# A change to a kernel

A Trainium2 kernel in Tile. Each change is traced through the code before it is run; then its result is given, and at the end why.

## The inputs

From the reference program:

~~~python
D_MODEL = 1024
BATCH = 1
SEQ = 256
DEPTH = 2
CTX_LEN = 256
GRID_W = 64
EPS = 1e-6
N_BRANCH = 4
BRANCH_W = 512
Q_BLOCK = 128
ROPE_BASE = 10000.0
MLA_HEADS = 8
MLA_NOPE = 64
MLA_ROPE = 32
MLA_V = 64
MLA_Q_RANK = 256
MLA_KV_RANK = 128
NA_HEADS = 8
NA_HEAD_DIM = 64
NA_WIN_R = 8
NA_WIN_C = 16
HY_WIDTH = 512
HY_ORDER = 2
HY_SHORT = 3
HY_EMB = 33
HY_FFN = 64
HY_TARGET = 1e-2
HY_FAST_DECAY_PCT = 0.3
HY_SLOW_DECAY_PCT = 1.5
GLA_HEADS = 4
GLA_DK = 64
GLA_DV = 128
GLA_GATE_RANK = 16
GLA_TAU = 16.0
GLA_CHUNK = 64
IN_TOTAL = (MLA_Q_RANK + MLA_KV_RANK + MLA_ROPE + MLA_HEADS * MLA_V
            + 4 * NA_HEADS * NA_HEAD_DIM + (HY_ORDER + 2) * HY_WIDTH
            + 2 * GLA_HEADS * GLA_DK + 2 * GLA_HEADS * GLA_DV + 2 * GLA_GATE_RANK
            + N_BRANCH * D_MODEL)
Z_NAMES = ('mla_z', 'na_z', 'hy_z', 'gla_z')
kernel_name = 'hybrid_parallel_mla_na_hyena_gla'
~~~

The reference program's inputs, by name, type and shape:

~~~text
x: float32 [1, 256, 1024]
c: float32 [1, 1024]
ctx: float32 [1, 256, 1024]
c_ctx: float32 [1024]
ada_w: float32 [2, 1024, 3072]
ada_b: float32 [2, 3072]
pre_g: float32 [2, 1024]
post_g: float32 [2, 1024]
w_in: float32 [2, 1024, 10688]
mla_q_norm: float32 [2, 256]
mla_w_uq: float32 [2, 256, 768]
mla_kv_norm: float32 [2, 128]
mla_w_ukv: float32 [2, 128, 1024]
na_rpb: float32 [2, 8, 15, 31]
hy_conv_w: float32 [2, 3, 1536]
hy_conv_b: float32 [2, 1536]
hy_pe_w1: float32 [2, 33, 64]
hy_pe_b1: float32 [2, 64]
hy_pe_freq: float32 [2, 2, 64]
hy_pe_w2: float32 [2, 64, 64]
hy_pe_b2: float32 [2, 64]
hy_pe_w3: float32 [2, 64, 2048]
hy_skip: float32 [2, 2, 512]
gla_wg2: float32 [2, 2, 16, 256]
gla_bg: float32 [2, 2, 256]
gla_norm: float32 [2, 128]
w_branch: float32 [2, 4, 512, 1024]
w_out: float32 [2, 1024, 1024]
~~~

## The kernel

This version passes the check below. Parts that the changes do not touch are left out, as marked.

~~~python
import math
from contextlib import ExitStack, nullcontext
import numpy as np
import concourse.bass as bass
import concourse.tile as tile
from concourse import mybir
F32 = mybir.dt.float32
F32R = mybir.dt.float32r
U8 = mybir.dt.uint8
AF = mybir.ActivationFunctionType
ALU = mybir.AluOpType
AX = mybir.AxisListType
P = 128
D = 1024
KT = D // P
# ... lines 16 to 19 left out
GRID_W = 64
EPS = 1e-6
CHUNK = 64
# ... lines 23 to 36 left out
    for name, at in (
        [(z, _start(z)) for z in Z_NAMES]
        + [(f"na_{c}", _start("na_qkv") + 512 * i) for i, c in enumerate("qkv")]
        + [(f"hy_{c}", _start("hy_proj") + 512 * i) for i, c in enumerate(("x1", "x2", "u"))]
        + [("gla_qk", _start("gla_qk")), ("gla_v", _start("gla_v"))]
        + [(f"merge{i}", _start("merge") + 512 * i) for i in range(8)]
# ... lines 43 to 53 left out
PAR = {}
# ... lines 55 to 60 left out
def _constants():
# ... lines 62 to 76 left out
    lo, hi = math.log(1e-2) / 1.5, math.log(1e-2) / 0.3
# ... lines 78 to 90 left out
    sc = 96.0 ** -0.5
# ... lines 92 to 96 left out
    same = a // CHUNK == b // CHUNK
    out["causal"] = np.stack([same & (a <= b), same & (a >= b)], axis=1).astype(f32)
    return out
def _pieces(w, k, n):
    b, rows, cols = w.shape
    return w.reshape(b, rows // (k * P), k, P, cols // n, n).transpose(0, 4, 1, 3, 2, 5).reshape(b, -1)
def _layout(x, c, ctx, c_ctx, ada_w, ada_b, pre_g, post_g, w_in, mla_q_norm, mla_w_uq, mla_kv_norm, mla_w_ukv, na_rpb,
            hy_conv_w, hy_conv_b, hy_pe_w1, hy_pe_b1, hy_pe_freq, hy_pe_w2, hy_pe_b2, hy_pe_w3, hy_skip, gla_wg2, gla_bg,
            gla_norm, w_branch, w_out):
    L = DEPTH
# ... lines 107 to 128 left out
    put("sel", np.stack([(np.arange(P) % 32 == v)[None].repeat(L, 0) for v in range(2)], axis=2))
    put("q_norm", mla_q_norm.reshape(L, 2, P).transpose(0, 2, 1))
    put("kv_norm", mla_kv_norm.reshape(L, 1, P).transpose(0, 2, 1))
# ... lines 132 to 137 left out
    put("b2", np.concatenate([hy_pe_b2, hy_pe_b2], axis=1)[:, :, None])
    put("f2", np.concatenate([hy_pe_freq[:, 1]] * 2, axis=1)[:, :, None])
    d["par"] = par
    perm = np.concatenate([np.arange(8, 16), np.arange(0, 8), np.arange(24, 32), np.arange(16, 24)])
# ... lines 142 to 145 left out
    d["w_uq"] = mla_w_uq[:, :, np.concatenate(qcols)].reshape(L, 2, P, 1024).transpose(0, 2, 1, 3)
    kv = np.arange(1024).reshape(8, 128)
    d["w_ukv"] = mla_w_ukv[:, :, np.concatenate([kv[:, :64].ravel(), kv[:, 64:].ravel()])]
# ... lines 149 to 152 left out
    bias = np.full((L, 8, 4, GRID_W, 4, GRID_W), f32(-1e30))
    for r in range(4):
        for rr in range(4):
            bias[:, :, r, :, rr, :] = np.where(inside, na_rpb[:, :, rr - r + 7][:, :, dcol], f32(-1e30))
    d["na_bias"] = bias.reshape(L, 8, 2, P, 256).transpose(0, 1, 3, 2, 4)
    d["w1"] = hy_pe_w1
    d["w2"] = np.concatenate([hy_pe_w2, hy_pe_w2], axis=2)
    d["w3"] = np.concatenate([hy_pe_w3, hy_pe_w3], axis=1)
    d["skip"] = hy_skip
# ... lines 162 to 168 stand in the diff
PI_C2 = float(np.float32(TWO_PI - PI_C1))
PI_C3 = float(np.float32(TWO_PI - PI_C1 - PI_C2))
PI_MAX = 3.1415925
MAGIC = 12582912.0
ADA_AT = (6.0, 8.0, 6.0, 11.0, 15.0, 17.0, 17.5, 19.5)
WAIT = {
    "ada_sum": (1.34, 0.38),
# ... lines 176 to 179 left out
    "norm_ab": (0.16, 0.79),
    "norm_step": (1.25, 0.61),
    "filt_in": (3.1, 4.0),
    "filt_sin1": (6.0, 15.54),
    "filt_sin2": (6.0, 4.8),
    "filt_w3": (4.0, 3.22),
    "filt_step": (0.5, 0.59),
    "filt_sum": (10.0, 11.8),
    "filt_norm": (7.2, 15.6),
# ... lines 189 to 194 stand in the diff
    "latents": (10.5, 12.0),
    "latents_out": (4.21, 0.7),
    "mla_keys": (1.6, 1.78),
    "mla_v": (0.32, 0.22),
    "mla_k": (0.8, 0.5),
    "mla_q": (0.25, 0.5),
    "mla_q_out": (1.7, 1.69),
# ... lines 202 to 218 left out
    "gla_keys": (6.0, 6.0),
    "gla_kT": (0.9, 1.07),
    "gla_at": (0.5, 0.5),
    "gla_scores": (6.1, 4.0),
    "gla_o": (2.0, 0.57),
    "merged": (4.6, 3.55),
    "merged_step": (0.48, 0.0),
# ... lines 226 to 232 stand in the diff
class Block:
    def __init__(self, ctx, tc, dram, out):
        self.tc, self.nc, self.d, self.out = tc, tc.nc, dram, out
        pool = lambda name, bufs, **kw: ctx.enter_context(tc.tile_pool(name=name, bufs=bufs, **kw))
        self.const = pool("const", 1)
        self.small = pool("small", 1)
        self.hp = pool("hp", 1)
        self.mg = pool("mg", 4)
        self.raw = pool("raw", 3)
        self.wp = pool("wp", 8)
# ... lines 243 to 245 left out
        self.tp = pool("tp", 15)
# ... lines 247 to 249 left out
        self.pa = pool("pa", 4, space=bass.MemoryType.PSUM)
        self.pt = pool("pt", 2, space=bass.MemoryType.PSUM)
# ... lines 252 to 256 left out
    def spawn(self, gen, prio):
        t = Task(gen, prio, self.clock)
        i = len(self.tasks)
        while i and self.tasks[i - 1].prio > prio:
            i -= 1
        self.tasks.insert(i, t)
        return t
    def drive(self):
        while self.tasks:
            go, soon = None, None
            for t in self.tasks:
# ... lines 268 to 271 left out
                if t.ready <= self.clock:
                    go = t
                    break
                soon = t.ready if soon is None else min(soon, t.ready)
            if go is None:
                assert soon is not None, "tasks wait for one another"
# ... lines 278 to 288 left out
    def wait(self, name):
        return WAIT[name][self.l]
    def name(self, base):
        self.n += 1
        return f"{base}_{self.n}"
    def S(self, base="s", shape=(P, 512)):
        return self.s.tile(list(shape), F32, tag="s", name=self.name(base))
    def T(self, base="t", shape=(P, 512)):
        return self.tp.tile(list(shape), F32, tag="t", name=self.name(base))
# ... lines 298 to 302 left out
    def pair(self, pool, base):
        tag = "s" if pool is self.s else "t"
        return [pool.tile([P, 512], F32R, tag=tag, name=self.name(base)) for _ in range(2)]
    def G(self, base, shape=(P, 512)):
        return self.gt.tile(list(shape), F32, tag="gt", name=self.name(base))
    def t(self, cols, base="tiny"):
        return self.tiny.tile([P, cols], F32, tag=f"t{cols}", name=self.name(base))
    def ps(self, pool, base, shape=(P, 512)):
        return pool.tile(list(shape), F32, tag="ps", name=self.name(base))
    def mul(self, eng, out, a, b):
        eng.tensor_tensor(out=out, in0=a, in1=b, op=ALU.mult)
    def add(self, eng, out, a, b):
        eng.tensor_tensor(out=out, in0=a, in1=b, op=ALU.add)
    def sub(self, eng, out, a, b):
        eng.tensor_tensor(out=out, in0=a, in1=b, op=ALU.subtract)
    def stt(self, out, a, s, b, op0, op1):
        self.nc.vector.scalar_tensor_tensor(out=out, in0=a, scalar=s, in1=b, op0=op0, op1=op1)
    def ts(self, out, a, s1, op0, s2=None, op1=None, eng=None):
        kw = {} if op1 is None else {"op1": op1}
        (eng or self.nc.vector).tensor_scalar(out=out, in0=a, scalar1=s1, scalar2=s2, op0=op0, **kw)
    def mm(self, out, lhsT, rhs, start=True, stop=True, skip=False, cost=None):
        self.nc.tensor.matmul(out, lhsT, rhs, start=start, stop=stop, skip_group_check=skip)
        if cost is None:
            cols = 1
            for w in rhs.shape[1:]:
                cols *= w
            cost = cols / 2400 if rhs.dtype == F32R else 4 * max(cols, 64) / 2400
        self.clock += cost
    def mm3(self, out, l, r, start, stop):
        self.mm(out, l[0], r[0], start, False, skip=True)
        self.mm(out, l[0], r[1], False, False, skip=True)
        self.mm(out, l[1], r[0], False, stop, skip=True)
# ... lines 335 to 340 stand in the diff
        nc.gpsimd.tensor_scalar(out=m, in0=ss, scalar1=scale, scalar2=EPS, op0=ALU.mult, op1=ALU.add)
        nc.gpsimd.tensor_tensor(out=r, in0=m, in1=self.mhalf[:, :cols], op=ALU.pow)
        return r
    def split(self, hi, lo, src, lo_eng=None):
        self.nc.scalar.copy(hi, src)
        self.sub(lo_eng or self.nc.vector, lo, src, hi.bitcast(F32))
    def piece(self, src, k, n, spare=False):
        nc = self.nc
        raw = self.raw.tile([P, 1024], F32, tag="raw", name=self.name("raw"))
        nc.sync.dma_start(raw[:, : k * n], src.rearrange("(p f) -> p f", p=P))
        out = []
        m = k * n // 2
        for f in range(2):
            if spare:
                hi, lo = (t[:, :m] for t in self.pair(self.s, "w"))
            else:
                hi, lo = (self.wp.tile([P, 512], F32R, tag=tag, name=self.name(tag))[:, :m] for tag in ("wh", "wl"))
            sl = slice(f * m, (f + 1) * m)
            nc.scalar.copy(hi, raw[:, sl])
            self.sub(nc.vector, lo, raw[:, sl], hi.bitcast(F32))
            out += [[t[:, i * n : i * n + n] for t in (hi, lo)] for i in range(k // 2)]
# ... lines 362 to 365 left out
    def w_tok(self, l, name):
        return self.rows([self.w_in(l, name, i, 2, 512) for i in range(4)])
# ... lines 368 to 371 left out
    def rows(halves):
# ... lines 373 to 384 left out
        ps = self.ps(self.pmm, base)
# ... lines 386 to 391 left out
        ps = self.ps(self.pmm, "pc")
# ... lines 393 to 400 left out
    def setup(self):
        nc, d = self.nc, self.d
        C = self.const
        cc = C.tile([P, KT, 2], F32, tag="cc", name="cc")
        nc.scalar.dma_start(cc, d["cc"])
        self.par = []
        self.mhalf = C.tile([P, 4], F32, tag="mhalf", name="mhalf")
# ... lines 408 to 413 left out
        nc.scalar.activation(th, cc, AF.Tanh, scale=0.5)
# ... lines 415 to 419 left out
    def load_first(self):
        nc, d = self.nc, self.d
        C = self.const
# ... lines 423 to 429 left out
    def setup_rest(self):
        nc, d = self.nc, self.d
        C = self.const
        self.kr_tab = C.tile([P, 2, 2, 32], F32, tag="kr_tab", name="kr_tab")
        nc.sync.dma_start(self.kr_tab, d["kr_tab"])
        self.causal = C.tile([P, 2, P], U8, tag="causal", name="causal")
# ... lines 436 to 443 left out
    def pp(self, l, name, i=0, rows=P):
        o, _ = PAR[name]
        return self.par[l][:rows, o + i : o + i + 1]
    def ada_load(self, l, part, j, half, tiles):
        src = self.d["ada_w"][l, part, j, half].rearrange("p k n -> p (k n)")
# ... lines 449 to 452 left out
    def ada_raw(self):
        return [self.raw.tile([P, 1024], F32, tag="raw", name=self.name("adaw"))]
# ... lines 455 to 457 left out
    def ada_sum(self, l, part, j, rows):
        nc = self.nc
        o, _ = PAR["sel"]
        sel = self.par[l][:, o : o + 2]
        ps = self.ps(self.pt, "adat")
# ... lines 463 to 471 left out
        dst = self.ab[l][:, :, part, 2 * j : 2 * j + 2]
# ... lines 473 to 477 left out
        return self.small.tile([P, 256], F32, tag=f"rows{i}", name=self.name("rows"))
    def ada_first(self, pieces):
        for j in range(4):
            yield 0
            for part in range(2):
# ... lines 483 to 486 left out
                rows = self.ada_rows(part)
# ... lines 488 to 491 left out
    def ada_rest(self):
        for l, part in ((0, 2), (1, 0), (1, 1), (1, 2)):
            for j in range(4):
                rows = self.ada_rows(j % 2)
                for half in range(2):
                    w = self.ada_load(l, part, j, half, self.ada_raw())
                    yield self.wait("ada_load")
                    ps = self.ps(self.pa, "ada")
                    self.ada_mm(half, w, ps, True, True)
                    if half:
                        self.add(self.nc.vector, rows, rows, ps[:, 0:256])
                    else:
                        self.nc.vector.tensor_copy(rows, ps[:, 0:256])
                    yield self.wait("ada_gap")
                self.ada_sum(l, part, j, rows)
            if l == 1 and part == 1:
                self.abq[1] = 4
    def gates(self, l, streams):
        nc, d = self.nc, self.d
        out = {s: [] for s in streams}
        for half in range(2):
            sl = slice(half * 512, half * 512 + 512)
            pg = self.T("pg")
            nc.gpsimd.dma_start(pg, d["post_g"][l : l + 1, sl].to_broadcast([P, 512]))
            for s in streams:
                g = self.S("gate")
                nc.gpsimd.dma_start(g, self.gate[l][1 - s : 2 - s, sl].to_broadcast([P, 512]))
                self.mul(nc.gpsimd, g, g, pg)
                out[s].append(g)
        return out
    def norm_in(self, l, s, xt):
        nc = self.nc
        yield self.wait("norm_first" if l == 0 else "norm")
        v = 1 - s
        ab = self.ab[l]
        xn = []
        for i in range(2):
            ss = self.t(1, "ss")
            a = [self.T("xn"), self.T("xn")]
# ... lines 531 to 552 stand in the diff
                if kk:
                    nc.scalar.activation(h32[:, kk, :], ps[:, kk, :], AF.Identity, scale=a, bias=b)
                else:
                    self.ts(h32[:, kk, :], ps[:, kk, :], a, ALU.mult, b, ALU.add)
            self.split(*self.hT(s, 2 * q, 0, 256, 2), h32, nc.vector if q % 2 else nc.gpsimd)
            self.hq[s] = q + 1
            yield self.wait("norm_step")
    def sin_of(self, ps, l, bn, fn):
# ... lines 561 to 563 left out
        self.ts(arg, ps, self.pp(l, bn), ALU.add, self.pp(l, fn), ALU.mult)
        self.ts(k, arg, 1.0 / TWO_PI, ALU.mult, MAGIC, ALU.add)
        self.ts(k, k, MAGIC, ALU.subtract)
        self.stt(r, k, -PI_C1, arg, ALU.mult, ALU.add)
        self.stt(arg, k, -PI_C2, r, ALU.mult, ALU.add)
        self.stt(r, k, -PI_C3, arg, ALU.mult, ALU.add)
        self.ts(r, r, PI_MAX, ALU.min, -PI_MAX, ALU.max)
# ... lines 571 to 580 left out
    def filter_in(self, l, n):
# ... lines 582 to 587 left out
        skip = (self.T if l else self.S)("skip")
# ... lines 589 to 596 left out
    def filters(self, l, loaded=None):
# ... lines 598 to 600 left out
        ps = self.ps(self.pa, "f1")
# ... lines 602 to 605 left out
        ps = self.ps(self.pa, "f2")
# ... lines 607 to 613 left out
        for n in range(2):
            f, ab = {}, {}
            win = win or self.window(self.T)
            skip, w3s = more[n] if more else self.filter_in(l, n)
            parts = []
            for dr in range(2):
                w3 = w3s[dr]
                hi, lo = self.F("w3h", F32R, "gh"), self.F("w3l", F32R, "gl")
# ... lines 622 to 645 left out
            sm = {}
# ... lines 647 to 651 left out
            for im in range(2):
                r = []
                for e in range(2):
                    ps = self.ps(self.pa, "hd")
                    self.mm(ps, self.dft[:, 2 * e + im, :], sm[e] if im == 0 else f[0, e])
                    t = self.F("hd")
                    self.mul(nc.vector, t, ps, rn)
                    r.append(t)
                    yield self.wait("filt_dft")
                if im == 0:
                    self.add(nc.gpsimd, r[0], r[0], skip)
                a = self.F("ha")
                self.add(nc.gpsimd, a, r[0], r[1])
                self.sub(nc.vector, r[0], r[0], r[1])
# ... lines 666 to 668 left out
    def zgate(self, l, name, outs, merge_tiles=False):
        nc = self.nc
        g = []
        lo = outs[0] * 256
        for ct in range(4):
            ps = yield from self.proj_chan(l, name, ct, outs)
            if merge_tiles:
                if ct % 2 == 0:
                    pair = self.M("zg")
                z = pair[:, ct % 2, :]
            else:
                z = self.S("zg")
            nc.scalar.activation(z[:, lo:], ps[:, lo:], AF.Tanh, scale=0.5)
            self.stt(z[:, lo:], z[:, lo:], 1.0, ps[:, lo:], ALU.add, ALU.mult)
            g.append(z)
# ... lines 684 to 728 stand in the diff
    def values(self, units, pts, v, ys, g, ct, s):
        yield lambda: all(u.done for u in units) and g() and self.filt_task.done
        py = self.ps(self.pa, "y")
        nb = 2 * len(pts[0])
        for b in range(nb):
            for h in range(2):
                self.mm(py[64 * h : 64 * h + 64, 0:256], v(b, ct * P + 64 * h, ct * P + 64 * h + 64), pts[h][b // 2][:, b % 2, :],
                        b == 0, b == nb - 1, cost=0.22)
        sl = slice(s * 256, s * 256 + 256)
        self.gated(ys, ct, py[:, 0:256], g()[ct][:, sl], sl)
        yield self.wait("values_out")
    def gated(self, ys, ct, src, g, sl):
        nc = self.nc
        y = self.T("y32")
        self.mul(nc.vector, y[:, sl], src, g)
        self.split(ys[0][ct][:, sl], ys[1][ct][:, sl], y[:, sl], nc.gpsimd)
    def latent_in(self, l, ws, streams, outs, lats):
        ps = {2 * s + i: self.ps(self.pa if s == 1 - l else self.pmm, "pa") for s in streams for i in range(2)}
        for tt, q in [(tt, q) for q in (0, 1) for tt in ps] + [(tt, q) for tt in ps for q in (2, 3)]:
# ... lines 748 to 751 left out
            for a, b in ((0, 448),) if l == 0 else ((0, 224), (224, 448)) if tt // 2 in outs else ((256, 448),):
                for kt in (2 * q, 2 * q + 1):
                    w = [t[:, a % n : a % n + b - a] for t in ws(a // n)(kt)]
                    self.mm3(ps[tt][:, a:b], self.hT(tt // 2, kt, tt % 2 * P, tt % 2 * P + P), w, kt == 0 and a != 224, kt == KT - 1)
            if q == 3:
                lats.append(self.spawn(self.latents(l, ps[tt], tt, tt // 2 in outs), 0))
    def latents(self, l, ps, tt, full):
        nc = self.nc
        s = tt // 2
        xt, kr, junk = self.T("xt"), self.T("kr"), self.T("junk")
        ss = self.t(2, "lss")
        if full:
            nc.scalar.activation(junk[:, 0:256], ps[:, 0:256], AF.Square, scale=1.0 / 16, accum_out=ss[:, 0:1])
# ... lines 765 to 772 stand in the diff
        if s == 1:
            v4 = lambda a: a.rearrange("p (h s e) -> p h s e", h=2, s=2)
            self.mul(nc.gpsimd, kr[:, 64:96], kr[:, 0:32], self.kr_tab[:, tt - 2, 0, :])
            self.mul(nc.gpsimd, v4(kr[:, 96:128]), v4(kr[:, 0:32])[:, :, ::-1, :], v4(self.kr_tab[:, tt - 2, 1, :]))
            self.add(nc.gpsimd, kr[:, 0:32], kr[:, 64:96], kr[:, 96:128])
# ... lines 778 to 794 stand in the diff
        lo = outs[0] * 256
        raw = self.ada_raw()[0]
        nc.sync.dma_start(raw, d["w_ukv"][l])
        wk = [self.pair(self.s, "wukv") for _ in range(2)]
        for i in (1, 0):
            self.split(*wk[i], raw[:, i * 512 : i * 512 + 512])
        tab = self.S("qtab", (P, 2, 256))
        nc.gpsimd.dma_start(tab, d["q_tab"])
        ks = [self.pair(self.s, "k") for _ in range(2)]
        for h, rows in ((0, slice(64, 128)), (1, slice(0, 64))):
            kh, kl = (t[rows, :] for t in ks[h])
            self.split(kh, kl, self.rotT[rows, :], nc.gpsimd)
        yield self.wait("mla_keys")
        v = []
        for tt in range(4):
            if tt % 2 == 0:
                pair = self.M("mlav")
            v.append(pair[:, tt % 2, :])
            ps = self.ps(self.pa, "mv")
            self.mm3(ps, [t[:, tt * P : tt * P + P] for t in self.ckvT], wk[1], True, True)
            nc.scalar.copy(v[tt], ps)
            yield self.wait("mla_v")
        def load_q(ct):
            raw = self.ada_raw()[0][:, 0:512]
            nc.sync.dma_start(raw.rearrange("p (b n) -> p b n", b=2), d["w_uq"][l, :, :, ct * 256 : ct * 256 + 256])
            return raw
        wq_next = load_q(0)
        for ct in range(4):
            wq = self.pair(self.tp, "wuq")
# ... lines 824 to 833 left out
            for h in range(2):
# ... lines 835 to 837 left out
                hi, lw = self.pair(self.tp, "q")
                q = self.T("q")
                if lo == 0:
                    sc = self.q_ctx[:, h : h + 1]
# ... lines 842 to 853 left out
        for tt in range(4):
# ... lines 855 to 858 left out
    def na_qk(self, l, outs, qs, ks):
        nc = self.nc
        lo = outs[0] * 256
        for ct in range(4):
            yield lambda: self.na_ct >= ct - 2
            for streams, dst, scale in ((outs, qs, 0.125), ((0, 1), ks, 1.0)):
                ps = yield from self.proj_chan(l, "na_q" if dst is qs else "na_k", ct, streams)
                a = streams[0] * 256
                hi, lw = self.pair(self.s, "qk")
# ... lines 868 to 870 left out
    def na(self, l, outs, qs, ks, v, g, ys):
        nc, d = self.nc, self.d
        for ct in range(4):
            self.na_ct = ct
            bias = []
# ... lines 876 to 883 left out
    def short_conv(self, l, which, ps, ct, outs, keep=False):
        nc = self.nc
        lo = outs[0] * 256
# ... lines 887 to 914 left out
    def hyena_gate(self, l, outs, g):
        lo = outs[0] * 256
# ... lines 917 to 923 left out
    def hyena(self, l, outs, u, x1, g2, ys):
        nc = self.nc
        for n in range(2):
            H = []
# ... lines 928 to 931 left out
            for s in outs:
                ua, ub = [], []
                for im in range(2):
                    po = self.ps(self.pa, "uo")
# ... lines 936 to 947 left out
                for k, uu in enumerate((ua, ub)):
                    e1, e2 = (nc.vector, nc.gpsimd) if k == 0 else (nc.vector, nc.vector)
                    hr, hi = H[2 * k], H[2 * k + 1]
# ... lines 951 to 973 left out
                else:
                    sl = slice(s * 256, s * 256 + 256)
                    for ct in range(4):
                        ps = self.ps(self.pt, "yc")
                        for e in range(2):
                            for im in range(2):
                                self.mm(ps[:, e * P : e * P + P], pq[e][im][:, ct * P : ct * P + P], self.dft[:, 4 + 2 * e + im, :],
# ... lines 981 to 983 left out
                        self.mul(nc.vector, tv(y[:, sl]), ps[:, 0:256].rearrange("p (e j) -> p e j", e=2), tv(g2[ct][:, sl]))
                        self.split(ys[0][ct][:, sl], ys[1][ct][:, sl], y[:, sl], nc.gpsimd)
# ... lines 986 to 988 left out
    def gla_in(self, l, outs):
        nc = self.nc
        lo = outs[0] * 256
        q, k = [], []
        for ct in range(4):
            ps = yield from self.proj_chan(l, "gla_qk", ct, outs if ct < 2 else (0, 1))
            t = self.S("gqk")
            if ct < 2:
                nc.scalar.activation(t[:, lo:], ps[:, lo:], AF.Copy, scale=0.125)
                q.append(t)
            else:
                nc.scalar.copy(t, ps)
                k.append(t)
        v = yield from self.tok_values(l, "gla_v")
        return q, k, v
    def gla(self, l, outs, qkv, g, ys):
# ... lines 1005 to 1018 stand in the diff
                self.ts(mx, ps, bg, ALU.add, 0.0, ALU.max)
                self.sub(nc.vector, mx, mn, mx)
                la[p, r], es[p, r] = mn, mx
                yield self.wait("gla_logit")
        last = None
        for f, bias in ((AF.Exp, 0.0), (AF.Ln, 1.0)):
            for e in es.values():
                with self.tc.issue_after(last) if last is not None else nullcontext():
                    i = nc.scalar.activation(e, e, f, bias=bias)
                last = i.ins if hasattr(i, "ins") else i
# ... lines 1029 to 1056 stand in the diff
            yield self.wait("gla_turn")
        yield self.wait("gla_out")
    def gla_dir(self, p, r, outs, la, q, k, v, o):
        nc = self.nc
        lo = outs[0] * 256
        flip = (lambda a: a) if r == 0 else (lambda a: a[:, ::-1])
        order = list(range(8)) if r == 0 else [3, 2, 1, 0, 7, 6, 5, 4]
        mid, last = (31, 63) if r == 0 else (32, 0)
        b = self.T("gb")
        nc.vector.tensor_tensor_scan(out=flip(b), data0=self.scan_mask, data1=flip(la), initial=0.0, op0=ALU.mult, op1=ALU.add)
        bv = b.rearrange("p (c t) -> p c t", t=CHUNK)
# ... lines 1068 to 1070 left out
        self.sub(nc.gpsimd, fe, bl, bm)
        if r == 0:
            self.add(nc.gpsimd, fe[:, 0:7], fe[:, 0:7], bm[:, 1:8])
        else:
            self.add(nc.gpsimd, fe[:, 1:8], fe[:, 1:8], bm[:, 0:7])
            self.add(nc.gpsimd, fe[:, 0:1], fe[:, 0:1], bm[:, 7:8])
        f = self.t(8, "ff")
        nc.scalar.activation(f, fe, AF.Exp, scale=1.0 / 16)
        self.sub(nc.vector, bv, bv, bm.unsqueeze(2).to_broadcast([P, 8, CHUNK]))
        eq, kt_ = b, self.T("ktl")
# ... lines 1081 to 1091 stand in the diff
            self.tr(ps[:, tt, :], kt_[:, tt * P : tt * P + P])
        kT = self.T("kT", (P, 4, P))
        nc.scalar.copy(kT, ps)
        yield self.wait("gla_kT")
        kv = [self.ps(self.pt, "kv0"), self.ps(self.pt, "kv1")]
        for par in range(2):
            for c in order[:-1]:
                if c % 2 != par:
                    continue
                rows = slice(64 * par, 64 * par + 64)
                for h in range(2):
                    self.mm(kv[par][64 * h : 64 * h + 64, (c // 2) * P : (c // 2) * P + P], kT[rows, c // 2, h * 64 : h * 64 + 64],
                            v(c // 2, (2 * p + h) * P, (2 * p + h) * P + P)[rows], cost=0.11)
        st = {}
        u = None
        sbufs = [self.T("st", (P, 4, P)) if n // 4 in [i // 4 for i, c in enumerate(order) if i and c // 4 in outs] else None for n in (0, 4)]
        ut = self.T("ut", (P, 4, P))
        for n, c in enumerate(order[:-1]):
            src = kv[c % 2][:, (c // 2) * P : (c // 2) * P + P]
            un = ut[:, n % 4, :]
            if u is None:
                nc.vector.tensor_copy(un, src)
            else:
                self.stt(un, u, f[:, order[n - 1] : order[n - 1] + 1], src, ALU.mult, ALU.add)
            u = un
            nxt = order[n + 1]
            if nxt // 4 in outs:
# ... lines 1119 to 1160 stand in the diff
        for s in outs:
            for t in range(2):
                ps = yield from self.tok(w, self.hT, KT, s, t, "pj")
                gates[s, t] = self.G("gt")
                self.nc.scalar.activation(gates[s, t], ps, AF.Tanh, scale=0.5)
        return gates
    def branch_w(self, l, i, c):
        return self.rows([self.piece(self.d["w_branch"][l, i, c, j], 2, 512) for j in range(2)])
    def merge_one(self, w, s, t, c, g, ys, merged, first, eng=None):
        lhs = lambda s, kt, a, b: [y[kt][:, s * 256 + a : s * 256 + b] for y in ys]
        ps = yield from self.tok(w, lhs, 4, s, t, "br")
        dst = merged[s, c][:, t, :]
        if first:
            self.stt(dst, g, 1.0, ps, ALU.add, ALU.mult)
        else:
            self.stt(g, g, 1.0, ps, ALU.add, ALU.mult)
            self.add(eng or self.nc.gpsimd, dst, dst, g)
    def turn_merged(self, s, half, merged, mT):
# ... lines 1179 to 1183 left out
        hi, lo = mT[s]
        for i in range(2):
            ps = self.ps(self.pt, "mt", (P, 4, P))
            for kk in range(4):
                self.tr(ps[:, kk, :], merged[s, half][:, i, kk * P : kk * P + P])
            hv, lv = hi[:, 4 * half : 4 * half + 4, i * P : i * P + P], lo[:, 4 * half : 4 * half + 4, i * P : i * P + P]
            nc.scalar.activation(hv, ps, AF.Copy, scale=0.25)
            self.stt(lv, ps, 0.25, hv.bitcast(F32), ALU.mult, ALU.subtract)
            yield self.wait("merged_step")
        yield self.wait("merged_out")
    def project_out(self, l, streams, mT, turns, gate):
        nc, d = self.nc, self.d
        ws = {half: self.rows([self.piece(d["w_out"][l, half, j], 2, 512, half == 1) for j in range(4)]) for half in (1, 0)}
        for s in streams:
            o = {}
            for i in range(2):
                tt = 2 * s + i
                ss = self.t(2, "pss")
                x = [self.T("x") for _ in range(2)]
                for half in range(2):
                    nc.gpsimd.dma_start(x[half], (d["xin"] if l == 0 else self.xres)[tt][:, half * 512 : half * 512 + 512])
                if i == 0:
                    ps = {half: self.ps(self.pmm, "wo") for half in (1, 0)}
                for step in (0, 1) if i == 0 else ((0, 1),):
                    for half in (1, 0):
                        if i:
                            ps[half] = self.ps(self.pmm, "wo")
                        for k in (step,) if i == 0 else step:
                            yield lambda: turns[s, k].done
                            for kt in range(4 * k, 4 * k + 4):
                                self.mm3(ps[half], [t[:, kt, i * P : i * P + P] for t in mT[s]], ws[half](kt), kt == 0, kt == KT - 1)
                                yield 0
                        if i == 0 and step == 0:
                            continue
                        if i == 0:
                            o[half] = self.M("o")
                        junk = self.T("junk")
# ... lines 1221 to 1228 stand in the diff
                    self.stt(y, y, r, x[half], ALU.mult, ALU.add)
                    if l == DEPTH - 1:
                        nc.sync.dma_start(self.out[i][:, sl], y)
                    elif s == 1:
                        nc.gpsimd.dma_start(self.xres[tt][:, sl], y)
            if l < DEPTH - 1:
                self.spawn(self.norm_in(l + 1, s, [o[0], o[1]]), 0)
    def layer(self, l, ws):
        nc, d = self.nc, self.d
        self.l = l
        outs = (0, 1) if l < DEPTH - 1 else (1,)
# ... lines 1240 to 1246 stand in the diff
            ws = lambda c: w
        else:
            halves = {c: self.rows(self.w_latent(l, (2 * c, 2 * c + 1))) for c in (1, 0)}
            ws = halves.get
        for g in ((0, 1),) if l == 0 else ((1,), (0,)):
            a = self.spawn(self.latent_in(l, ws, g, outs, lats), 0)
            if g[0] in outs:
                yield lambda: a.done
        gz = {}
        ys = self.ytiles()
        def start_mla():
            yield lambda: len(lats) == 4 and all(t.done for t in lats)
            yield from self.mla(l, outs, lambda: gz.get("mla"), ys)
        mla = self.spawn(start_mla(), 1)
        gz["mla"] = yield from self.zgate(l, "mla_z", outs, True)
        qkv = yield from self.gla_in(l, outs)
        if l == 0:
            self.rest = self.spawn(self.ada_rest(), 2)
        gates = yield from self.gate_list(l, 0, (0,), outs)
        yield lambda: mla.done
        for s in outs:
            for half in range(2):
                merged[s, half] = self.M("merged")
        box = {}
        yield from self.merge_list(l, 0, (0,), gates, ys, merged, True)
        gla = self.spawn(self.gla(l, outs, qkv, lambda: gz.get("gla"), box), 1)
# ... lines 1273 to 1298 left out
        self.units, self.pvs = [], []
# ... lines 1300 to 1327 left out
    def main(self):
        nc, d = self.nc, self.d
        self.setup()
        self.h, self.ht, self.hq, self.abq, self.aq = {}, {}, [0, 0], [0, 0], 0
# ... lines 1332 to 1338 left out
        early = lambda half: [self.wp.tile([P, 512], F32, tag=("wh", "wl")[half], name=self.name("adaw")) for _ in range(2)]
        xt = {}
# ... lines 1341 to 1380 left out
~~~

## The check

Each version is built for the chip and then run in the instruction-level simulator with its race detector on. The run must end, and the outputs must be finite and agree with the reference within bounds. A version can fail by a data race, a semaphore race, a deadlock, NaN or inf, wrong values, a read of memory that it has not written, or a refusal by the build. The simulator fills memory that was never written with NaN and refuses most reads of bytes that still belong to an earlier tile. Tile gives a tile its slot at its first write; tiles of one tag take their slots in the order in which the code first writes them, while other ready work may be reordered; a deadlock over slots is found when the kernel is built.

## Change 1, to the kernel above

~~~diff
--- before.py
+++ after.py
@@ -162,7 +162,7 @@
     wg = np.zeros((L, 32, 2, 2, P), f32)
     for r in range(2):
         wg[:, 16 * r : 16 * r + 16, r] = gla_wg2[:, r].reshape(L, 16, 2, P)
-    d["wg2"] = wg
+    d["wg2"] = np.concatenate([wg] * 3, axis=1)
     return {k: np.ascontiguousarray(v) for k, v in d.items()}
 TWO_PI = 2.0 * math.pi
 PI_C1 = 6.28125
@@ -189,6 +189,7 @@
     "filt_dft": (0.1, 0.5),
     "filt_out": (1.82, 4.9),
     "probs": (5.63, 6.4),
+    "probs2": (7.2, 7.6),
     "probs_out": (1.36, 1.13),
     "values_out": (1.14, 5.3),
     "latent_in": (1.5, 1.5),
@@ -226,7 +227,6 @@
     "merged_out": (1.6, 1.44),
     "norm_first": (2.15, 8.0),
 }
-UNITS = (3, 3)
 class Task:
     def __init__(self, gen, prio, ready):
         self.gen, self.prio, self.ready, self.cond, self.done = gen, prio, ready, None, False
@@ -335,6 +335,11 @@
     def tr(self, out, in_):
         self.nc.tensor.transpose(out, in_, self.ident)
         self.clock += 0.107
+    def rstd_of(self, halves, s1):
+        r = self.t(1, "rstd")
+        self.ts(s1, halves[:, 0:1], halves[:, 1:2], ALU.add, 1.0 / D, ALU.mult)
+        self.ts(r, s1, EPS, ALU.add, -0.5, ALU.pow)
+        return r
     def rstd(self, ss, cols, scale=1.0):
         nc = self.nc
         m, r = self.t(cols, "ms"), self.t(cols, "rstd")
@@ -531,22 +536,21 @@
             ss2 = self.t(2, "ss2")
             for j in range(2):
                 nc.scalar.activation(a[j], xt[j][:, i, :], AF.Square, accum_out=ss2[:, j : j + 1])
-            self.add(nc.vector, ss, ss2[:, 0:1], ss2[:, 1:2])
-            r = self.rstd(ss, 1, 1.0 / D)
+            r = self.rstd_of(ss2, ss)
             for j in range(2):
                 self.ts(a[j], xt[j][:, i, :], r, ALU.mult)
             xn.append(a)
         self.h_alloc(l, s)
         yield self.wait("norm_turn")
         for q in range(4):
-            if self.abq[l] <= q:
-                yield lambda: self.abq[l] > q
-                yield self.wait("norm_ab")
             ps = self.ps(self.pt, "ht", (P, 2, 256))
             for kk in range(2):
                 kt = 2 * q + kk
                 for i in range(2):
                     self.tr(ps[:, kk, i * P : i * P + P], xn[i][kt // 4][:, (kt % 4) * P : (kt % 4) * P + P])
+            if self.abq[l] <= q:
+                yield lambda: self.abq[l] > q
+                yield self.wait("norm_ab")
             h32 = self.T("h32", (P, 2, 256))
             for kk in range(2):
                 a, b = (ab[:, v, i, 2 * q + kk : 2 * q + kk + 1] for i in (1, 0))
@@ -684,45 +688,52 @@
         return g
     def ytiles(self):
         return ([self.F("gh", F32R, "gh") for _ in range(4)], [self.F("gl", F32R, "gl") for _ in range(4)])
-    def unit(self, q, k, nk, bias, pt):
-        nc = self.nc
-        ps = self.ps(self.pa, "sc")
-        self.mm3(ps[:, :nk], q, k, True, True)
-        if bias is not None:
-            self.add(nc.vector, ps[:, 256:512], ps[:, 256:512], bias)
-        mx, sm, rs = self.t(1, "mx"), self.t(1, "sm"), self.t(1, "rs")
-        nc.vector.tensor_reduce(out=mx, in_=ps[:, :nk], axis=AX.X, op=ALU.max, negate=True)
-        p = self.T("p")
-        nc.scalar.activation(p[:, :nk], ps[:, :nk], AF.Exp, bias=mx, scale=1.0, accum_out=sm)
-        nc.vector.reciprocal(rs, sm)
-        self.ts(p[:, :nk], p[:, :nk], rs, ALU.mult)
-        yield self.wait("probs")
+    def unit(self, qk, nk, bias, pts):
+        nc = self.nc
+        nh = len(qk)
+        ps = [self.ps(self.pa, "sc") for _ in qk]
+        for i, (a, b) in enumerate(((0, 0), (0, 1), (1, 0))):
+            for h, (q, k) in enumerate(qk):
+                self.mm(ps[h][:, :nk], q[a], k[b], i == 0, i == 2, skip=True, cost=nk / 2400 / nh)
+        ps_, p = [], []
+        for h in range(nh):
+            if bias is not None:
+                self.add(nc.vector, ps[h][:, 256:512], ps[h][:, 256:512], bias[h])
+            mx, sm, rs = self.t(1, "mx"), self.t(1, "sm"), self.t(1, "rs")
+            nc.vector.tensor_reduce(out=mx, in_=ps[h][:, :nk], axis=AX.X, op=ALU.max, negate=True)
+            p.append(self.T("p"))
+            nc.scalar.activation(p[h][:, :nk], ps[h][:, :nk], AF.Exp, bias=mx, scale=1.0, accum_out=sm)
+            ps_.append((sm, rs))
+        for h, (sm, rs) in enumerate(ps_):
+            nc.vector.reciprocal(rs, sm)
+            self.ts(p[h][:, :nk], p[h][:, :nk], rs, ALU.mult)
+        yield self.wait("probs" if nh == 1 else "probs2")
         nb = nk // P
-        pp = self.ps(self.pt, "pt", (P, 4, P))
-        for b in range(nb):
-            self.tr(pp[:, b, :], p[:, b * P : b * P + P])
-        for b in range(0, nb, 2):
-            if b:
-                nc.vector.tensor_copy(pt[b // 2], pp[:, b : b + 2, :])
-            else:
-                nc.scalar.copy(pt[b // 2], pp[:, b : b + 2, :])
+        for h in range(nh):
+            pp = self.ps(self.pt, "pt", (P, 4, P))
+            for b in range(nb):
+                self.tr(pp[:, b, :], p[h][:, b * P : b * P + P])
+            for b in range(0, nb, 2):
+                if b:
+                    nc.vector.tensor_copy(pts[h][b // 2], pp[:, b : b + 2, :])
+                else:
+                    nc.scalar.copy(pts[h][b // 2], pp[:, b : b + 2, :])
         yield self.wait("probs_out")
     def attention(self, outs, qk, v, bias, ys, g, ct):
+        groups, most = (((0,), (1,)), 3) if bias is None else (((0, 1),), 2)
         last = None
         for s in outs:
             nk = 256 if s == 0 else 512
-            units, pts = [], []
-            for h in range(2):
-                pt = [self.T("pt", (P, 2, 256)) for _ in range(nk // 256)]
-                for i in range(2):
-                    yield lambda: sum(not u.done for u in self.units) < UNITS[self.l]
-                    q, k = qk(h, s * 256 + i * P, nk)
-                    u = self.spawn(self.unit(q, k, nk, bias[h][:, i, :] if s == 1 and bias is not None else None,
-                                             [t[:, :, i * P : i * P + P] for t in pt]), 0)
-                    self.units = [w for w in self.units if not w.done] + [u]
-                    units.append(u)
-                    yield 0
-                pts.append(pt)
+            units = []
+            pts = [[self.T("pt", (P, 2, 256)) for _ in range(nk // 256)] for h in range(2)]
+            for hs, i in ((hs, i) for hs in groups for i in range(2)):
+                yield lambda: sum(not u.done for u in self.units) < most
+                u = self.spawn(self.unit([qk(h, s * 256 + i * P, nk) for h in hs], nk,
+                                         [bias[h][:, i, :] for h in hs] if s == 1 and bias is not None else None,
+                                         [[t[:, :, i * P : i * P + P] for t in pts[h]] for h in hs]), 0)
+                self.units = [w for w in self.units if not w.done] + [u]
+                units.append(u)
+                yield 0
             last = self.spawn(self.values(units, pts, v, ys, g, ct, s), 0)
             self.pvs.append(last)
         return last
@@ -765,8 +776,10 @@
         else:
             nc.gpsimd.memset(ss[:, 0:1], 1.0)
         nc.scalar.activation(junk[:, 256:384], ps[:, 256:384], AF.Square, scale=128 ** -0.5, accum_out=ss[:, 1:2])
-        r = self.rstd(ss, 2)
-        nc.vector.tensor_copy(kr[:, 0:64], ps[:, 384:448])
+        r = self.t(2, "rstd")
+        self.ts(r, ss, EPS, ALU.add, -0.5, ALU.pow)
+        nc.vector.tensor_copy(kr[:, 0:32], ps[:, 384:416])
+        nc.vector.tensor_copy(kr[:, 128:224].rearrange("p (r e) -> p r e", r=3), ps[:, 416:448].unsqueeze(1).to_broadcast([P, 3, 32]))
         if full:
             self.ts(xt[:, 0:256], ps[:, 0:256], r[:, 0:1], ALU.mult)
         self.ts(xt[:, 256:384], ps[:, 256:384], r[:, 1:2], ALU.mult)
@@ -778,17 +791,20 @@
         nc.gpsimd.tensor_copy(xt[:, 384:512].rearrange("p (r e) -> p r e", r=4), kr[:, 0:32].unsqueeze(1).to_broadcast([P, 4, 32]))
         yield self.wait("latents")
         sl = slice(tt * P, tt * P + P)
-        pp = self.ps(self.pt, "lat", (P, 4, P))
+        pp = self.ps(self.pa, "lat", (P, 4, P))
         for b in range(0 if full else 2, 4):
             self.tr(pp[:, b, :], xt[:, b * P : b * P + P])
-        for b, dst, g in [(b, self.cqT[b], self.pp(l, "q_norm", b)) for b in range(2) if full] + [(2, self.ckvT, self.pp(l, "kv_norm"))]:
-            hi, lo = (t[:, sl] for t in dst)
-            nc.scalar.activation(hi, pp[:, b, :], AF.Copy, scale=g)
-            self.stt(lo, pp[:, b, :], g, hi.bitcast(F32), ALU.mult, ALU.subtract)
+        parts = [(b, self.cqT[b], self.pp(l, "q_norm", b)) for b in range(2) if full] + [(2, self.ckvT, self.pp(l, "kv_norm"))]
+        for b, dst, g in parts:
+            nc.scalar.activation(dst[0][:, sl], pp[:, b, :], AF.Copy, scale=g)
         nc.scalar.copy(self.rotT[:, sl], pp[:, 3, :])
+        for b, dst, g in parts:
+            self.stt(dst[1][:, sl], pp[:, b, :], g, dst[0][:, sl].bitcast(F32), ALU.mult, ALU.subtract)
         pg = self.ps(self.pt, "glrp")
-        self.tr(pg[:32, 0:P], kr[:, 32:64])
-        nc.scalar.copy(self.glrT[:32, sl], pg[:32, 0:P])
+        self.tr(pg[:96, 0:P], kr[:, 128:224])
+        g = self.glrT[:96, sl]
+        nc.scalar.copy(g, pg[:96, 0:P])
+        self.sub(nc.vector, g[64:96], pg[64:96, 0:P], g[64:96].bitcast(F32))
         yield self.wait("latents_out")
     def mla(self, l, outs, g, ys):
         nc, d = self.nc, self.d
@@ -1005,14 +1021,17 @@
         nc, d = self.nc, self.d
         q, k, v = qkv
         lo = outs[0] * 256
-        wg = self.T("wg2", (P, 2, 2, P))
-        nc.gpsimd.dma_start(wg[:32], d["wg2"][l])
+        raw = self.T("wg2", (P, 2, 2, P))
+        nc.gpsimd.dma_start(raw[:96], d["wg2"][l])
+        wg = self.tp.tile([P, 2, 2, P], F32R, tag="t", name=self.name("wg"))
+        nc.scalar.copy(wg[:96], raw[:96])
+        self.sub(nc.vector, wg[32:64], raw[32:64], wg[32:64].bitcast(F32))
         yield self.wait("gla_in")
         la, es = {}, {}
         for p in range(2):
             for r in range(2):
                 ps = self.ps(self.pa, "lg")
-                self.mm(ps, wg[:32, r, p, :], self.glrT[:32, :])
+                self.mm(ps, wg[:96, r, p, :], self.glrT[:96, :])
                 mn, mx = self.S("mn"), self.T("ee")
                 bg = self.pp(l, "bg", 2 * r + p)
                 self.ts(mn, ps, bg, ALU.add, 0.0, ALU.min)
@@ -1029,28 +1048,30 @@
         for key, e in es.items():
             self.sub(nc.gpsimd, la[key], la[key], e)
         yield self.wait("gla_decay")
-        o = {tt: self.S("glao") for tt in range(2 * outs[0], 4)}
+        o = [self.S("glao", (P, 4, P)) for _ in range(4)]
         for p in range(2):
             ts_ = []
             for r in range(2):
                 ts_.append(self.spawn(self.gla_dir(p, r, outs, la[p, r], q[p], k[p], v, o), 0))
                 yield self.wait("gla_dir")
             yield lambda: all(t.done for t in ts_)
-        ss = {}
-        for tt in o:
-            sq, ss[tt] = self.T("osq"), self.t(4, "oss")
-            nc.scalar.activation(sq, o[tt], AF.Square)
-            nc.vector.tensor_reduce(out=ss[tt], in_=sq.rearrange("p (h e) -> p h e", h=4), axis=AX.X, op=ALU.add)
-        for tt in o:
-            rs = self.rstd(ss[tt], 4, 1.0 / P)
-            ov = o[tt].rearrange("p (h e) -> p h e", h=4)
-            self.mul(nc.vector, ov, ov, rs.unsqueeze(2).to_broadcast([P, 4, P]))
+        t0 = 2 * outs[0]
+        nt = 4 - t0
+        ss = []
+        for h in range(4):
+            sq = self.T("osq", (P, 4, P))
+            ss.append(self.t(4, "oss"))
+            nc.scalar.activation(sq[:, t0:], o[h][:, t0:], AF.Square)
+            nc.vector.tensor_reduce(out=ss[h][:, :nt], in_=sq[:, t0:], axis=AX.X, op=ALU.add)
+        for h in range(4):
+            rs = self.rstd(ss[h][:, :nt], nt, 1.0 / P)
+            self.mul(nc.vector, o[h][:, t0:], o[h][:, t0:], rs.unsqueeze(2).to_broadcast([P, nt, P]))
         yield self.wait("gla_norm")
         yield lambda: g() is not None
         for h in range(4):
             ps = self.ps(self.pt, "ot")
-            for tt in o:
-                self.tr(ps[:, tt * P : tt * P + P], o[tt][:, h * P : h * P + P])
+            for tt in range(t0, 4):
+                self.tr(ps[:, tt * P : tt * P + P], o[h][:, tt, :])
             y = self.T("y32")
             self.stt(y[:, lo:], ps[:, lo:], self.pp(l, "gla_norm"), g()[h][:, lo:], ALU.mult, ALU.mult)
             self.split(ys[0][h][:, lo:], ys[1][h][:, lo:], y[:, lo:], nc.gpsimd)
@@ -1081,11 +1102,8 @@
         nc.scalar.activation(kt_, b, AF.Exp, scale=-1.0 / 16)
         self.mul(nc.vector, kt_, kt_, k)
         nc.scalar.activation(eq[:, lo:], b[:, lo:], AF.Exp, scale=1.0 / 16)
-        qp = [self.T("qp"), self.T("qp")]
-        for h in range(2):
-            z, w = slice(64 * (1 - h), 64 * (1 - h) + 64), slice(64 * h, 64 * h + 64)
-            nc.gpsimd.memset(qp[h][z, lo:], 0.0)
-            self.mul(nc.vector, qp[h][w, lo:], q[w, lo:], eq[w, lo:])
+        qt = self.T("qp")
+        self.mul(nc.vector, qt[:, lo:], q[:, lo:], eq[:, lo:])
         yield self.wait("gla_keys")
         ps = self.ps(self.pt, "ktp", (P, 4, P))
         for tt in range(4):
@@ -1119,42 +1137,45 @@
                 s_ = sbufs[(n + 1) // 4][:, (n + 1) % 4, :]
                 self.ts(s_, u, f[:, c : c + 1], ALU.mult, eng=nc.gpsimd)
                 st[nxt] = s_
-        ats = {}
-        for s in outs:
-            at = ats[s] = self.T("at", (P, 2, 2, P))
-            nc.gpsimd.memset(at, 0.0)
-            ps = self.ps(self.pa, "atp", (P, 2, 2, P))
-            for i in range(2):
-                tt = 2 * s + i
+        tts = [2 * s + i for s in outs for i in range(2)]
+        t0 = tts[0]
+        ps = [self.ps(self.pa, "atp", (P, 4, CHUNK)) for _ in range(2)]
+        at = [self.T("at", (P, 4, P)) for _ in range(2)]
+        for h in range(2):
+            nc.gpsimd.memset(at[h][:, t0:], 0.0)
+        for tt in tts:
+            for h in range(2):
+                rows = slice(64 * h, 64 * h + 64)
+                for cc in range(2):
+                    t = slice(tt * P + 64 * cc, tt * P + 64 * cc + 64)
+                    self.mm(ps[h][64 * cc : 64 * cc + 64, tt, :], kt_[rows, t], qt[rows, t], cost=0.035)
+        for h in range(2):
+            for cc in range(2):
+                rows = slice(64 * cc, 64 * cc + 64)
+                nc.vector.copy_predicated(at[h][rows, t0:, 64 * cc : 64 * cc + 64],
+                                          self.causal[rows, r, 64 * cc : 64 * cc + 64].unsqueeze(1).to_broadcast([64, len(tts), 64]),
+                                          ps[h][rows, t0:, :])
+        yield self.wait("gla_at")
+        yield self.wait("gla_scores")
+        po = [self.ps(self.pa, "go", (P, 4, P)) for _ in range(2)]
+        for tt in tts:
+            for h in range(2):
+                self.mm(po[h][:, tt, :], at[h][:, tt, :], v(tt, (2 * p + h) * P, (2 * p + h) * P + P), tt == t0, False, skip=True)
+        for tt in tts:
+            for cc in range(2):
+                c = 2 * tt + cc
+                if c not in st:
+                    continue
                 for h in range(2):
-                    self.mm(ps[:, i, h, :], kt_[:, tt * P : tt * P + P], qp[h][:, tt * P : tt * P + P])
-            nc.vector.copy_predicated(at.rearrange("p i h t -> p (i h) t"), self.causal[:, r, :].unsqueeze(1).to_broadcast([P, 4, P]),
-                                      ps.rearrange("p i h t -> p (i h) t"))
-            yield self.wait("gla_at")
-        yield self.wait("gla_scores")
-        for s in outs:
-            at = ats[s]
-            po = self.ps(self.pa, "go", (P, 2, 2, P))
-            for i in range(2):
-                tt = 2 * s + i
-                for h in range(2):
-                    self.mm(po[:, i, h, :], at[:, i, h, :], v(tt, (2 * p + h) * P, (2 * p + h) * P + P), i == 0 and h == 0, False, skip=True)
-            for i in range(2):
-                tt = 2 * s + i
-                for cc in range(2):
-                    c = 2 * tt + cc
-                    if c not in st:
-                        continue
-                    for h in range(2):
-                        self.mm(po[64 * cc : 64 * cc + 64, i, h, :], qp[h][:, c * CHUNK : c * CHUNK + CHUNK], st[c], False, True, skip=True)
-            for i in range(2):
-                dst = o[2 * s + i][:, 2 * p * P : 2 * p * P + 2 * P]
-                src = po[:, i].rearrange("p h t -> p (h t)")
-                if r == 0:
-                    nc.scalar.copy(dst, src)
-                else:
-                    self.add(nc.vector, dst, dst, src)
-            yield self.wait("gla_o")
+                    rows = slice(64 * h, 64 * h + 64)
+                    self.mm(po[h][64 * cc : 64 * cc + 64, tt, :], qt[rows, c * CHUNK : c * CHUNK + CHUNK], st[c][rows], False, True, skip=True, cost=0.06)
+        for h in range(2):
+            dst, src = o[2 * p + h][:, t0:], po[h][:, t0:]
+            if r == 0:
+                nc.scalar.copy(dst, src)
+            else:
+                self.add(nc.vector, dst, dst, src)
+        yield self.wait("gla_o")
     def merge_gates(self, l, i, c, outs):
         w = self.w_tok(l, f"merge{2 * i + c}")
         gates = {}
@@ -1221,8 +1242,7 @@
                         nc.scalar.activation(junk, ps[half], AF.Square, accum_out=ss[:, half : half + 1])
                         self.mul(nc.vector, o[half][:, i, :], ps[half], gate[s][half])
                 s1 = self.t(1, "ss")
-                self.add(nc.vector, s1, ss[:, 0:1], ss[:, 1:2])
-                r = self.rstd(s1, 1, 1.0 / D)
+                r = self.rstd_of(ss, s1)
                 for half in (1, 0):
                     sl = slice(half * 512, half * 512 + 512)
                     y = o[half][:, i, :]
@@ -1240,7 +1260,7 @@
         merged = {}
         self.units, self.pvs = [], []
         self.cqT = [self.pair(self.s, "cqT"), self.pair(self.s, "cqT")]
-        self.ckvT, self.rotT, self.glrT = self.pair(self.s, "ckvT"), self.S("rotT"), self.S("glrT")
+        self.ckvT, self.rotT, self.glrT = self.pair(self.s, "ckvT"), self.S("rotT"), self.s.tile([P, 512], F32R, tag="s", name=self.name("glrT"))
         lats = []
         if l == 0:
             w = self.rows(ws)
~~~

### Trace

1. The hunks in order.
- `d["wg2"]`: three stacked copies, 96 rows per layer. `WAIT["probs2"]` is added and `UNITS` removed.
- `rstd_of`: VectorE add/mult, then add/pow, on `t1` tiles.
- `norm_in`: `rstd_of` is used, and the `pt` tile `ht` with its transposes now precedes the wait on `abq`.
- `unit`/`attention`: one or two heads per unit. `pa` tiles `sc`, T tiles `p` and `pts`; limit 3 or 2.
- `latents`: VectorE pow, a new `kr[:, 128:224]`, `lat` in `pa`, `glrT` 96 rows in F32R.
- `gla`: F32R `wg`, and `o` indexed by head instead of by token tile.
- `gla_dir`: one `qt` in place of two padded `qp`; row-tiled matmuls; `atp`, `at`, `go` per head.
- `project_out` uses `rstd_of`; `layer` allocates `glrT` in F32R.

2. Gate weights. Rows 0:32, 32:64 and 64:96 start as the same weights. `nc.scalar.copy(wg[:96], raw[:96])` writes the rounded value to all. Then `self.sub(nc.vector, wg[32:64], raw[32:64], wg[32:64].bitcast(F32))` leaves the low part in the middle. In `glrT`, all 96 rows get the rounded value and `g[64:96]` becomes the low part. The sum over K=96 is hi·hi + lo_w·hi_g + hi_w·lo_g, the same three products as `mm3`. Both subtractions keep one start partition (32 or 64) for inputs and output, so no VectorE op has SBUF inputs in two quadrants.

3. Are the 96 transposed columns written? `kr[:, 128:224]` is 3 x 32 copies of `ps[:, 416:448]`. The layer 1 context range `(256, 448)` includes those columns. The old `kr[:, 32:64]` is no longer written; its printed reader, the old transpose, is gone. The rotation uses 0:32 and 64:128, disjoint from 128:224. `pg[:96, 0:P]` is 512 bytes per partition, in one bank. All four `tt` fill `glrT[:96, :]`; `lats` must hold 4 finished tasks before MLA starts.

4. `rstd_of`. For `norm_in`, `halves` is `ss2`, both columns from `accum_out`. The result is ((a+b)/1024 + EPS)^-0.5, the old value. In `project_out`, both columns of `ss` are written for half 1 and 0 before `s1`. In `latents`, column 0 is either the accumulator or the GpSimd memset. Scalar operands are a `[P,1]` pointer and immediates, which VectorE takes. The Trainium skill does not say how `pow` rounds there.

5. `norm_in` holds a `pt` tile over the wait. Can this close a cycle? `pt` has 2 slots. `ada_sum` also takes `self.ps(self.pt, "adat")` and writes `ab`. With one norm waiting, `ht` holds one slot and `adat` takes the other: it ends. If the norms of both streams wait at the same time, two `ht` tiles fill the pool. Their readers need `ab` written after `adat`, and `adat` needs a slot: a true cycle.

6. Does that overlap occur in layer 0? Suppose `ada_first` meets the eight `ADA_AT` values in turn. The j groups then end near 8, 11, 17 and 19.5, while `norm_step` is 1.25, so one norm that starts early does wait. A second one waits too only if it reaches its `q` before the same increment. Its spawn, the arrival of its `x`, and the increments of `abq[0]` stand in left-out lines of `ada_first` and `main`. The overlap is neither shown nor excluded. In layer 1, `abq[1] = 4` is set by `ada_rest`, spawned in layer 0 before its merging; `norm_in(1, ...)` starts only in `project_out`, far later. The suspicion stays open for layer 0 alone.

7. Units. Products (0,0), (0,1), (1,0) start at i=0 and stop at i=2, with each head in its own bank. Two heads write two `sc` tiles of the four in `pa`. Both are read by the reduce and `Exp` before any yield, so no unit suspends with `pa` held. `sm` and `rs` are written before use. In layer 0 the grouping gives for NA i=0 and i=1 with heads (0,1); for MLA head 0 i=0,1, then head 1. All blocks of `pts[h]` are therefore written before `values`, which waits on every unit. Stream 0 has `nk=256`, two transposes and one copy; stream 1 has four and two. Live `p` tiles go from 3 to 4 for NA. The remaining T users there are partly left out, so that total cannot be formed.

8. `lat` in `pa`. In layer 0 `latent_in` holds two `pa` tiles for stream 1 and two `pmm` tiles. `lat` for tt 0 takes a third. Its readers are the copies and subtractions that follow without a yield. It can be freed while the other two remain held, so at least one slot keeps circulating. Layer 1 holds two for stream 0, the same count. The ACT copies write each `dst[0]` before the `stt` reads it.

9. Scores in `gla_dir`. `kt_[rows, t]` and `qt[rows, t]` are 64 by 64, with output `ps[h][64*cc:..., tt, :]`. Head 0 uses row tile 0 and bank `ps[0]`; head 1 uses row tile 64 and bank `ps[1]`. The Trainium skill's PSUM page forbids simultaneous writes by different row tiles to one bank; the separate banks avoid that. Each region gets a single matmul, so clearing the bits in the bank loses no sum. At tt=0, cc=1 the block is keys and queries 64:128 and the mask is `causal[64:128, r, 64:128]`, as before. The off-diagonal blocks are zero from the memset.

10. Output sums. In layer 0, `po[h]` is 4 x 128 fp32, exactly 2 KiB. The matmul at `tt == t0` clears the bank's bits; tt 1, 2 and 3 find clear bits and overwrite. The state terms then add. For h=1 they use `qt[64:128]` and `st[c][64:128]`, which is that head's state, since `kv` places head h at partitions 64h. Zero padding is therefore unnecessary. In layer 1 `t0` is 2; tiles 0:2 are neither written nor read.

11. Does `o` order hold between directions? r=0 copies and r=1 adds. `spawn` puts an equal priority after existing tasks, and both directions make the same yields. r=0 starts earlier and stays first in the list, so its copy is traced first.

12. Norm of `o`. `sq[:, t0:]` reduced over X gives `nt` sums per head; `rstd` with `nt` 4 or 2 fits `mhalf[:, :cols]`. Transposing `o[h][:, tt, :]` gives channels of head h, matching `g()[h]`.

13. Slots. A direction drops one `qp`; `at` stays at two in layer 0 and grows by one in layer 1, offset by the dropped `qp`. `raw` beside `wg` adds one T tile until the subtraction into `wg[32:64]`. `glao` needs four S tiles in layer 1 instead of two. The size of the S pool is left out.

14. Weighing. Arithmetic, initialisation and bank use all close. The riskiest new access is the `ht` tile held over the `abq` wait; with one waiting norm the second `pt` slot closes it, and simultaneous waiting in layer 0 would be a deadlock. That overlap is not established by the printed lines. The forecast is a pass, with deadlock as the main alternative.

Verdict before the run: it passes the check (chance of passing: 66 in 100).

### Result

The version deadlocked.

~~~text
DeadlockException: Deadlock detected!
Tile adat_105_346 (needed by I-347, InstMatmult from kernel.py::324) is waiting for a slot of tag 'ps' of pool 'pt' (bufs=2); all of that tag's slots are held by ht_103_336, ht_104_341.
Tile wh_28_181 (needed by I-183, InstTensorCopy from kernel.py::364) is waiting for a slot of tag 'wh' of pool 'wp' (bufs=8); all of that tag's slots are held by adaw_10_145, adaw_11_146, adaw_14_153, adaw_15_154, adaw_18_161, adaw_19_162, wh_23_171, wh_25_175.
Tile raw_181_734 (needed by I-735, InstDMACopy from kernel.py::355) is waiting for a slot of tag 'raw' of pool 'raw' (bufs=3); all of that tag's slots are held by raw_27_179, raw_40_205, raw_45_215.
If the tiles on a line above must be live at the same time, raise bufs= for their tag or give some of them another tag.
  line 1397, in kernel: with tile.TileContext(nc, schedule_with_timeline_sim=True) as tc:
~~~

## Trying a fix

Step 5 found it: `ht_103_336` and `ht_104_341` hold both `pt` slots while `adat_105_346`, needed by matmul I-347, waits for one; the overlap step 6 left open occurs. The repair must test `abq` before allocating `ht`. The `wh` and `raw` lines are likely the stall behind it.

~~~diff
--- before.py
+++ after.py
@@ -544,4 +544,7 @@
         yield self.wait("norm_turn")
         for q in range(4):
+            if self.abq[l] <= q:
+                yield lambda: self.abq[l] > q
+                yield self.wait("norm_ab")
             ps = self.ps(self.pt, "ht", (P, 2, 256))
             for kk in range(2):
@@ -549,7 +552,4 @@
                 for i in range(2):
                     self.tr(ps[:, kk, i * P : i * P + P], xn[i][kt // 4][:, (kt % 4) * P : (kt % 4) * P + P])
-            if self.abq[l] <= q:
-                yield lambda: self.abq[l] > q
-                yield self.wait("norm_ab")
             h32 = self.T("h32", (P, 2, 256))
             for kk in range(2):
~~~

Each `ht` is now allocated, transposed into and read with no yield between, so no norm task holds a `pt` slot while `adat` is still to be written. This is the order of the passing kernel and adds no tile. The remaining risk is a fault the deadlock hid, such as the T and S slot totals in attention and `gla_dir`, whose other users are left out. Chance of passing: 82 in 100.

The patched version was refused by the build.

~~~text
DOES NOT COMPILE: (TensorScalarPtr: I-272)Source Kernel "kernel:"File "kernel.py",line 322 [INTERNAL_ERROR] [NCC_IXCG864] ISA check failed
 6# 0x00005639CDEF959B in bin/walrus_driver
[cut]
~~~

### A second try, on top of the first

The deadlock is gone and a refusal that it hid shows. The output is cut; it names a `TensorScalarPtr`, I-272, at line 322, likely the call inside `ts`, with a failed ISA check. `rstd_of` issues two such calls. Its first, a pointer add and an immediate multiply, resembles `self.ts(mn, ps, bg, ALU.add, 0.0, ALU.min)`, which the passing kernel builds. Its second brings `ALU.pow` to a VectorE `tensor_scalar`, where no passing line has it, so `pow` is the likely cause. `latents` has the same form. The helper `rstd` takes its power on GpSimd by `tensor_tensor` against `mhalf`. A repair has to send every power there. As `rstd` also scales, a plain add before it suffices, and both calls that the message cannot tell apart leave.

~~~diff
--- before.py
+++ after.py
@@ -337,8 +337,6 @@
         self.clock += 0.107
     def rstd_of(self, halves, s1):
-        r = self.t(1, "rstd")
-        self.ts(s1, halves[:, 0:1], halves[:, 1:2], ALU.add, 1.0 / D, ALU.mult)
-        self.ts(r, s1, EPS, ALU.add, -0.5, ALU.pow)
-        return r
+        self.add(self.nc.vector, s1, halves[:, 0:1], halves[:, 1:2])
+        return self.rstd(s1, 1, 1.0 / D)
     def rstd(self, ss, cols, scale=1.0):
         nc = self.nc
@@ -777,6 +775,5 @@
             nc.gpsimd.memset(ss[:, 0:1], 1.0)
         nc.scalar.activation(junk[:, 256:384], ps[:, 256:384], AF.Square, scale=128 ** -0.5, accum_out=ss[:, 1:2])
-        r = self.t(2, "rstd")
-        self.ts(r, ss, EPS, ALU.add, -0.5, ALU.pow)
+        r = self.rstd(ss, 2)
         nc.vector.tensor_copy(kr[:, 0:32], ps[:, 384:416])
         nc.vector.tensor_copy(kr[:, 128:224].rearrange("p (r e) -> p r e", r=3), ps[:, 416:448].unsqueeze(1).to_broadcast([P, 3, 32]))
~~~

All three changed users of the inverse root now issue the instructions of the passing kernel, with the same `t1` and `t2` tiles, so the refused form is gone from every printed place. The value stays ((a+b)/1024 + EPS)^-0.5. The build stopped at its first refusal, so a later one could still be hidden, and the new 96-row gate matmul and the row-tiled scores have not been simulated. Their traced arithmetic and banks close. Chance of passing: 82 in 100.

The patched version passed the check.

The runs confirm that the patched version builds and passes the simulator, though it was not run on a chip. The patch cures the deadlock, giving up the transposes done before the wait, for both streams. It also gives up the VectorE powers and the fused add. No run tested `ALU.pow` alone, so that reading remains unproven. The try says "no passing line has it", but lines are left out; only the printed ones show that. The first try says that the repair "must" test `abq` before `ht`, and the second that a repair "has to" send every power to GpSimd. The runs show only that the two repairs together pass, not that no other repair would.

## Why change 1 failed

The deciding rule is that a slot is freed only after its tile's last access, read or write. If the tiles held over a wait fill a tag, and the producer waited for needs that tag, nothing can end. It follows from the allocation order in the code. The order of the original kernel, wait first and `ht` after, protected these lines for both streams.

The second fault has another rule: each instruction must be in a form that the build's ISA check accepts, whatever its arithmetic. The refusal names neither operation nor operand. The runs show only that the version without both calls of `rstd_of` and without the like call in `latents` is accepted. They do not separate the power from the fused add and multiply. The original kernel used a plain VectorE add in `norm_in` and `project_out`, and GpSimd for the power in all three places.

On a chip. The build stops while the instructions are being ordered, so no program exists and nothing reaches a chip.

The trace in hindsight. Step 6 called the overlap "neither shown nor excluded", and step 14 set "with one waiting norm the second `pt` slot closes it" beside the deadlock of simultaneous waiting and still forecast a pass. That forecast relied on a single waiting norm, which no printed line enforces.

The printed code gave a warning. Both streams test the same `abq[l]`. Step 6's own group ends of 8, 11, 17 and 19.5 leave gaps of 3, 6 and 2.5 against a `norm_step` of 1.25, so a norm likely outruns the groups and parks. Two norms started before the last group could park at the same `q`. The removed order was the protection, and nothing replaced it.

Step 6's claim that layer 1 is safe because `norm_in` starts "far later" also quotes no line that orders `project_out` after `self.abq[1] = 4`. The runs do not settle it for the changed order; in the patched version no `ht` is held over that wait.

Step 4 checked the value and the kinds of scalar operand of the new calls, but not whether the build accepts each instruction as a whole. The refusal came from a call of this kind. Step 14 then weighed arithmetic, initialisation, bank use and deadlock, and left a refusal by the build out. The printed kernel takes this power on GpSimd from the tile `mhalf`, which was a reason to doubt the new form, though not a proof against it. The banks and sums of the gate matmul and of the scores held in the last run.

To carry over. When a change takes a pool slot before a wait instead of after it, count how many tasks can sit at that wait and check whether the producer they wait for needs a slot of the same tag. If waiting tasks can fill the tag, the producer needs it, and no printed line limits them, do not close the risk of a deadlock by assuming fewer tasks. When a change also brings an operation to an engine or an instruction form that no printed passing line uses, count a refusal by the build as a separate risk.
